# A change to a kernel

A Trainium2 kernel in raw Bass for eight cores. Each change is traced through the code before it is run; then its result is given, and at the end why.

## The reference

~~~python
import jax, jax.numpy as jnp
from jax import lax
import numpy as np
D_MODEL = 4096
BATCH = 4
SEQ = 2048
DEPTH = 1
MIX_WIDTH = D_MODEL
HEAD_DIM = 128
CONV_WIDTH = MIX_WIDTH // 2
GMLP_WIDTH = MIX_WIDTH - CONV_WIDTH
CONV_GROUPS = CONV_WIDTH // HEAD_DIM
GMLP_HEADS = GMLP_WIDTH // HEAD_DIM
CONV_K = 3
CHUNK = 128
D_FF = 4 * D_MODEL
IN_PROJ_WIDTH = 3 * CONV_WIDTH + 2 * GMLP_WIDTH
EPS = 1e-5
kernel_name = "hybrid_shortconv_gmlp_block"
def rmsnorm(x, g):
    xf = x.astype(jnp.float32)
    inv = lax.rsqrt(jnp.mean(xf * xf, axis=-1, keepdims=True) + EPS)
    return (xf * inv * g.astype(jnp.float32)).astype(x.dtype)
def short_conv_mixer(b_gate, c_gate, h_in, conv_w):
    h = c_gate * h_in
    S = h.shape[1]
    hp = jnp.pad(h, ((0, 0), (CONV_K - 1, 0), (0, 0)))
    y = conv_w[0] * hp[:, 0:S]
    for k in range(1, CONV_K):
        y = y + conv_w[k] * hp[:, k:k + S]
    return b_gate * y
def chunked_spatial_gating(u, v, spatial_w, spatial_b):
    bsz, S, _ = v.shape
    n_chunks = S // CHUNK
    causal = jnp.tril(jnp.ones((CHUNK, CHUNK), dtype=bool))
    w = jnp.where(causal[None], spatial_w, jnp.zeros((), spatial_w.dtype))
    vc = v.reshape(bsz, n_chunks, CHUNK, GMLP_HEADS, HEAD_DIM)
    s = jnp.einsum('hts,bcshd->bcthd', w, vc) + spatial_b.T[None, None, :, :, None]
    return u * s.reshape(bsz, S, GMLP_WIDTH)
def setup_inputs(seed: int = 0) -> dict:
    key = jax.random.key(seed)
    ks = jax.random.split(key, 13)
    f32 = jnp.float32
    x = jax.random.normal(ks[0], (BATCH, SEQ, D_MODEL), f32)
    mix_norm_g = 1.0 + 0.02 * jax.random.normal(ks[1], (DEPTH, D_MODEL), f32)
    w_in = jax.random.normal(ks[2], (DEPTH, D_MODEL, IN_PROJ_WIDTH), f32) * D_MODEL ** -0.5
    conv_w = jax.random.normal(ks[3], (DEPTH, CONV_K, CONV_WIDTH), f32) * CONV_K ** -0.5
    spatial_w = jax.random.normal(ks[4], (DEPTH, GMLP_HEADS, CHUNK, CHUNK), f32) * (0.5 * CHUNK ** -0.5)
    spatial_b = 1.0 + 0.02 * jax.random.normal(ks[5], (DEPTH, GMLP_HEADS, CHUNK), f32)
    conv_out_norm_g = 1.0 + 0.02 * jax.random.normal(ks[6], (DEPTH, CONV_WIDTH), f32)
    gmlp_out_norm_g = 1.0 + 0.02 * jax.random.normal(ks[7], (DEPTH, GMLP_WIDTH), f32)
    w_out = jax.random.normal(ks[8], (DEPTH, MIX_WIDTH, D_MODEL), f32) * MIX_WIDTH ** -0.5
    mlp_norm_g = 1.0 + 0.02 * jax.random.normal(ks[9], (DEPTH, D_MODEL), f32)
    w_up = jax.random.normal(ks[10], (DEPTH, D_MODEL, D_FF), f32) * D_MODEL ** -0.5
    w_down = jax.random.normal(ks[11], (DEPTH, D_FF, D_MODEL), f32) * D_FF ** -0.5
    final_norm_g = 1.0 + 0.02 * jax.random.normal(ks[12], (D_MODEL,), f32)
    return {"x": x, "mix_norm_g": mix_norm_g, "w_in": w_in, "conv_w": conv_w,
            "spatial_w": spatial_w, "spatial_b": spatial_b,
            "conv_out_norm_g": conv_out_norm_g, "gmlp_out_norm_g": gmlp_out_norm_g,
            "w_out": w_out, "mlp_norm_g": mlp_norm_g, "w_up": w_up, "w_down": w_down,
            "final_norm_g": final_norm_g}
def reference(x, mix_norm_g, w_in, conv_w, spatial_w, spatial_b, conv_out_norm_g,
              gmlp_out_norm_g, w_out, mlp_norm_g, w_up, w_down, final_norm_g):
    split_points = [CONV_WIDTH, 2 * CONV_WIDTH, 3 * CONV_WIDTH, 3 * CONV_WIDTH + GMLP_WIDTH]
    h = x
    for l in range(DEPTH):
        xn = rmsnorm(h, mix_norm_g[l])
        proj = jnp.einsum('bsd,de->bse', xn, w_in[l])
        b_gate, c_gate, h_in, u, v = jnp.split(proj, split_points, axis=-1)
        y_a = short_conv_mixer(b_gate, c_gate, h_in, conv_w[l])
        y_b = chunked_spatial_gating(jax.nn.gelu(u), jax.nn.gelu(v),
                                     spatial_w[l], spatial_b[l])
        y = jnp.concatenate([rmsnorm(y_a, conv_out_norm_g[l]),
                             rmsnorm(y_b, gmlp_out_norm_g[l])], axis=-1)
        h = h + jnp.einsum('bse,ed->bsd', y, w_out[l])
        xn = rmsnorm(h, mlp_norm_g[l])
        a = jnp.square(jax.nn.relu(jnp.einsum('bsd,df->bsf', xn, w_up[l])))
        h = h + jnp.einsum('bsf,fd->bsd', a, w_down[l])
    return rmsnorm(h, final_norm_g)
~~~

## The kernel

This version passes the check below. Parts that the changes do not touch are left out, as marked.

~~~python
import numpy as np
from contextlib import ExitStack
import concourse.bass as bass
import concourse.mybir as mybir
from concourse.bass_utils import run_bass_kernel_spmd
F32 = mybir.dt.float32
BF16 = mybir.dt.bfloat16
AF = mybir.ActivationFunctionType
ALU = mybir.AluOpType
AX = mybir.AxisListType
D = 4096
TOKC = 1024
H = 512
KC = 32
CW = 2048
DFF = 16384
EPS = 1e-5
NTT = 8
NW = 6
PB = 8192
class Tok:
    __slots__ = ("sem", "val")
    def __init__(self, sem, val):
        self.sem = sem
        self.val = val
class Buf:
    def __init__(self, name):
        self.name = name
        self.w = {}
        self.r = {}
        self.al = []
class Mem:
    def __init__(self):
        self.all = []
    def buf(self, name, lay, off, size):
        b = Buf(name)
        for lay2, o2, s2, b2 in self.all:
            if lay2 != lay and o2 < off + size and off < o2 + s2:
                b.al.append(b2)
                b2.al.append(b)
        self.all.append((lay, off, size, b))
        return b
class DmaSem:
    def __init__(self, sem):
        self.sem = sem
        self.val = 0
class Prog:
    def __init__(self, nc, es):
        self.nc = nc
        self.q = {e: [] for e in ("pe", "act", "dve", "pool", "sp")}
        self.sems = {}
        for e in ("pe", "act", "dve", "pool"):
            self.sems[e] = es.enter_context(nc.semaphore("c_" + e))
        self.cnt = {e: 0 for e in self.sems}
        self.waited = {}
    def wait(self, eng, tok):
        key = (eng, id(tok.sem))
        if self.waited.get(key, 0) >= tok.val:
            return
        self.waited[key] = tok.val
        sem, val = tok.sem, tok.val
        self.q[eng].append(lambda e: e.wait_ge(sem, val))
    def deps(self, eng, reads, writes, parts):
        need = {}
        def add(d):
            for k, t in d.items():
                if k not in need or need[k].val < t.val:
                    need[k] = t
# ... lines 69 to 77 left out
        for t in need.values():
            self.wait(eng, t)
    def commit(self, tok, reads, writes, parts):
        k = id(tok.sem)
        for b in reads:
            b.r[k] = tok
        for b in writes:
            b.w = {k: tok}
            b.r = {}
        for b in parts:
            b.w[k] = tok
    def op(self, eng, fn, reads=(), writes=(), parts=()):
        self.deps(eng, reads, writes, parts)
        self.cnt[eng] += 1
        sem = self.sems[eng]
        tok = Tok(sem, self.cnt[eng])
        self.q[eng].append(lambda e: fn(e).then_inc(sem, 1))
        self.commit(tok, reads, writes, parts)
        return tok
    def pe(self, fns, reads=(), writes=(), parts=()):
        self.deps("pe", reads, writes, parts)
        self.cnt["pe"] += 1
        sem = self.sems["pe"]
        tok = Tok(sem, self.cnt["pe"])
        for f in fns[:-1]:
            self.q["pe"].append(f)
        last = fns[-1]
        self.q["pe"].append(lambda e: last(e).then_inc(sem, 1))
        self.commit(tok, reads, writes, parts)
        return tok
    def dma(self, eng, dsem, fn, reads=(), writes=(), parts=()):
        self.deps(eng, reads, writes, parts)
        dsem.val += 16
        sem = dsem.sem
        tok = Tok(sem, dsem.val)
        self.q[eng].append(lambda e: fn(e).then_inc(sem, 16))
        self.commit(tok, reads, writes, parts)
        return tok
def build_nc():
    nc = bass.Bass("TRN2", target_bir_lowering=False)
    dt_in = lambda n, s: nc.dram_tensor(n, s, F32, kind="ExternalInput").ap()
# ... lines 119 to 128 left out
    sp_w = dt_in("sp_w", [16, 128, 128])
# ... lines 130 to 132 left out
    out = nc.dram_tensor("out", [TOKC, D], F32, kind="ExternalOutput").ap()
    h_d = nc.dram_tensor("h_d", [TOKC, D], F32, kind="Internal").ap()
    f_d = nc.dram_tensor("f_d", [TOKC, 2048], F32, kind="Internal").ap()
    a_d = nc.dram_tensor("a_d", [128, 128, TOKC], BF16, kind="Internal").ap()
    with ExitStack() as es:
        sb = lambda n, s, d: es.enter_context(nc.sbuf_tensor(n, s, d))
        X = sb("X", [128, KC * 514 + KC * 512], BF16)
        Y = sb("Y", [128, 16384], F32)
        WS = sb("WS", [128, NW * 4096], BF16)
        TMP = sb("TMP", [128, 6160], F32)
        WmT = sb("WmT", [128, 16 * 128], BF16)
        ident_f = sb("ident_f", [128, 128], F32)
        ident_b = sb("ident_b", [128, 128], BF16)
        ones_f = sb("ones_f", [128, 128], F32)
        biasr = sb("biasr", [128, 2 * 128], F32)
        convw = sb("convw", [128, 48], F32)
        gab = sb("gab", [128, 32], F32)
# ... lines 150 to 153 left out
        inv = sb("inv", [128, 48], F32)
        pst = [es.enter_context(nc.psum_tensor("ps%d" % i, [128, 512], F32)) for i in range(8)]
        P = Prog(nc, es)
        nsem = {"n": 0}
        def newsem():
            nsem["n"] += 1
            return DmaSem(es.enter_context(nc.semaphore("d%d" % nsem["n"])))
        XBO = KC * 514 * 2
        xv = [X[:, 0:KC * 514].rearrange("p (c t) -> p c t", t=514),
              X[:, KC * 514:].rearrange("p (c t) -> p c t", t=512)]
        MX, MY, MW, MT = Mem(), Mem(), Mem(), Mem()
        def xtok(half, kc, t0, n):
            o = (2 if half == 0 else 0) + t0
            return xv[half][:, kc, o:o + n]
        def yf(off, n):
            return Y[:, off // 4:off // 4 + n]
        def yb16(off, n):
            return Y[:, off // 4:off // 4 + n // 2].bitcast(BF16)
        def tf(off, n):
            return TMP[:, off // 4:off // 4 + n]
        def tb16(off, n):
            return TMP[:, off // 4:off // 4 + n // 2].bitcast(BF16)
        def wsf(off, n):
            return WS[:, off // 2:off // 2 + 2 * n].bitcast(F32)
        B_x1 = [MX.buf("x1_%d" % t, "x1", 0 if t < 4 else XBO, XBO if t < 4 else 32768) for t in range(NTT)]
        B_x1h = MX.buf("x1h", "x1", 0, XBO)
        B_x2 = [[MX.buf("x2_%d_%d" % (h, d), "x2", 0 if h == 0 else XBO, XBO if h == 0 else 32768)
                 for d in range(8)] for h in range(2)]
        B_acc = [[MX.buf("acc%d_%d" % (t, c), "acc", t * 8192 + c * 2048, 2048) for c in range(4)] for t in range(NTT)]
        acc = X[:, 0:32768].bitcast(F32).rearrange("p (t d) -> p t d", d=2048)
# ... lines 184 to 190 left out
        B_const = Buf("const")
        B_cw, B_gab, B_wm = Buf("cw"), Buf("gab"), Buf("wm")
        B_hs = [Buf("hs%d" % j) for j in range(16)]
        B_hd = [[Buf("hd%d_%d" % (t, c)) for c in range(8)] for t in range(NTT)]
        B_ad = [Buf("ad%d" % i) for i in range(8)]
        B_fd = [Buf("fd%d" % t) for t in range(NTT)]
        bk = {"n": 0}
        def bank():
            i = bk["n"] % 8
            bk["n"] += 1
            return pst[i], B_ps[i]
        conv_seq = [(j, 0) for j in range(4)] + [(j, 1) for j in range(4)] + [(j, None) for j in range(4, 16)]
        pieces = []
        for j, _ in conv_seq:
            pieces += [w_in[3 * j + k] for k in range(3)]
        for vb in range(4):
# ... lines 207 to 211 left out
        ws = {"issued": 0, "used": 0}
        def wissue(k=1):
            for _ in range(k):
                n = ws["issued"]
                if n >= len(pieces):
                    return
                ws["issued"] += 1
                s = n % NW
                src, dst = pieces[n], wslot[s]
                P.dma("pool", s_w[s], lambda e, src=src, dst=dst: e.dma_start(out=dst, in_=src), writes=[B_w[s]])
        def piece():
            n = ws["used"]
            assert n < ws["issued"]
            ws["used"] += 1
            return wslot[n % NW], B_w[n % NW]
        deferred = []
        def defer(n, fn):
            deferred.append([n, fn])
        def tick():
            ready = []
            for it in deferred:
                it[0] -= 1
            for it in list(deferred):
                if it[0] <= 0:
                    deferred.remove(it)
                    ready.append(it[1])
            for f in ready:
                f()
        def flush():
            while deferred:
                tick()
        grow = Y[0:2, 4096:8192]
        gbc = yf(16384, 4096)
        B_grow = MY.buf("grow", "grow", 16384, 16384)
        B_gbc = MY.buf("gbc", "pro", 16384, 16384)
        B_gbc.al.remove(B_grow)
        B_grow.al.remove(B_gbc)
        spw_f, spw_b = yf(0, 2048), yb16(8192, 2048)
        B_spw = MY.buf("spw", "pro", 0, 12288)
        par = yf(12288, 512)
        B_par = MY.buf("par", "pro", 12288, 2048)
        xst = [yf(32768, 4096), yf(49152, 4096),
               X[:, XBO // 2:XBO // 2 + 8192].bitcast(F32), X[:, XBO // 2 + 8192:XBO // 2 + 16384].bitcast(F32)]
        B_xst = [MY.buf("xs0", "pro", 32768, 16384), MY.buf("xs1", "pro", 49152, 16384),
                 MX.buf("xs2", "pro", XBO, 16384), MX.buf("xs3", "pro", XBO + 16384, 16384)]
        xslot = [0, 1, 2, 3, 0, 1, 0, 1]
        xn, junk = tb16(0, 4096), tb16(8192, 1024)
        B_xn, B_junk = MT.buf("xn", "pro", 0, 8192), MT.buf("junk", "pro", 8192, 2048)
        hst, hxn = wsf(4 * PB, 4096)[0:2, :], WS[0:2, 3 * 4096:4 * 4096]
        B_hst = MW.buf("hst", "pro", 4 * PB, 2 * PB)
        B_hxn = MW.buf("hxn", "pro", 3 * PB, PB)
        s_xs = [newsem() for _ in range(4)]
        s_one = [newsem() for _ in range(8)]
        P.dma("sp", s_one[0], lambda e: e.dma_start(out=hst, in_=xh), writes=[B_hst])
        P.dma("sp", s_one[1], lambda e: e.dma_start(out=grow, in_=mix_g.partition_broadcast(2)), writes=[B_grow])
        def xload(t):
            s = xslot[t]
            P.dma("sp", s_xs[s], lambda e, t=t, s=s: e.dma_start(out=xst[s], in_=x[t * 128:(t + 1) * 128, :]),
                  writes=[B_xst[s]])
        for t in range(4):
            xload(t)
        P.dma("act", s_one[2], lambda e: e.dma_start(out=par[0:48, 0:128],
                                                     in_=conv_w.rearrange("k (j p) -> (k j) p", p=128)), parts=[B_par])
        P.dma("act", s_one[3], lambda e: e.dma_start(out=par[0:16, 128:256],
                                                     in_=ga_d.rearrange("(j p) -> j p", p=128)), parts=[B_par])
        P.dma("act", s_one[4], lambda e: e.dma_start(out=par[0:16, 256:384],
                                                     in_=gb_d.rearrange("(j p) -> j p", p=128)), parts=[B_par])
        P.dma("act", s_one[5], lambda e: e.dma_start(out=spw_f.rearrange("p (h s) -> p h s", s=128),
                                                     in_=sp_w.rearrange("h t s -> t h s")), writes=[B_spw])
        P.op("dve", lambda e: e.memset(ones_f[:], 1.0), parts=[B_const])
        t_id = P.op("dve", lambda e: e.memset(ident_f[:], 0.0), parts=[B_const])
        P.op("pool", lambda e: e.affine_select(out=ident_f[:], in_=ident_f[:], pattern=[[-1, 128]],
                                               compare_op=ALU.not_equal, fill=1.0, base=0,
                                               channel_multiplier=1), writes=[B_const])
        P.op("dve", lambda e: e.tensor_copy(out=ident_b[:], in_=ident_f[:]), writes=[B_const])
        B_inv = Buf("inv")
        B_stx = [Buf("stx%d" % t) for t in range(9)]
        B_ix = [Buf("ix%d" % t) for t in range(9)]
        def x_stats(src, bsrc, t, n=128):
            for k in range(4):
                P.op("act", lambda e, k=k: e.activation(
                    out=junk[0:n, :], in_=src[0:n, k * 1024:(k + 1) * 1024], func=AF.Square,
                    accum_out=stx[0:n, t * 4 + k:t * 4 + k + 1]),
                    reads=[bsrc], writes=[B_junk], parts=[B_stx[t]])
            P.op("dve", lambda e: e.reduce_sum(out=inv[0:n, t:t + 1], in_=stx[0:n, t * 4:t * 4 + 4], axis=AX.X),
                 reads=[B_stx[t]], writes=[B_ix[t]])
            P.op("act", lambda e: e.activation(out=inv[0:n, t:t + 1], in_=inv[0:n, t:t + 1], func=AF.Sqrt,
                                               scale=1.0 / D, bias=EPS), reads=[B_ix[t]], writes=[B_ix[t]])
            P.op("dve", lambda e: e.reciprocal(out=inv[0:n, t:t + 1], in_=inv[0:n, t:t + 1]),
                 reads=[B_ix[t]], writes=[B_ix[t]])
        x_stats(hst, B_hst, 8, n=2)
        P.op("dve", lambda e: e.scalar_tensor_tensor(out=hxn, in0=hst, scalar=inv[0:2, 8:9], in1=grow,
                                                     op0=ALU.mult, op1=ALU.mult),
             reads=[B_hst, B_ix[8], B_grow], writes=[B_hxn])
        for k in range(8):
            b, bb = bank()
            P.pe([lambda e, b=b, k=k: e.matmul(b[:], lhsT=ones_f[0:1, :], rhs=grow[0:1, k * 512:(k + 1) * 512],
                                               start=True, stop=True)], reads=[B_grow, B_const], writes=[bb])
            P.op("act", lambda e, b=b, k=k: e.copy(out=gbc[:, k * 512:(k + 1) * 512], in_=b[:]),
                 reads=[bb], parts=[B_gbc, B_grow])
        b, bb = bank()
        fns = []
        hb16 = b[:].bitcast(BF16)
        for c in range(KC):
            fns.append(lambda e, c=c, hb16=hb16: e.transpose(out=hb16[:, c * 2:(c + 1) * 2],
                                                             in_=hxn[:, c * 128:(c + 1) * 128],
                                                             identity=ident_b[0:2, 0:2]))
        P.pe(fns, reads=[B_hxn, B_const], writes=[bb])
        P.op("dve", lambda e, hb16=hb16: e.tensor_copy(out=xv[0][:, :, 0:2],
                                                       in_=hb16[:, 0:64].rearrange("p (c t) -> p c t", t=2)),
             reads=[bb], writes=[B_x1h])
        b, bb = bank()
        P.pe([lambda e, b=b: e.transpose(out=b[:, 0:48], in_=par[0:48, 0:128], identity=ident_f[0:48, 0:48]),
              lambda e, b=b: e.transpose(out=b[:, 48:64], in_=par[0:16, 128:256], identity=ident_f[0:16, 0:16]),
              lambda e, b=b: e.transpose(out=b[:, 64:80], in_=par[0:16, 256:384], identity=ident_f[0:16, 0:16])],
             reads=[B_par, B_const], writes=[bb])
        P.op("dve", lambda e, b=b: e.tensor_copy(out=convw[:], in_=b[:, 0:48]), reads=[bb], writes=[B_cw])
        P.op("dve", lambda e, b=b: e.tensor_copy(out=gab[:], in_=b[:, 48:80]), reads=[bb], writes=[B_gab])
        def x_norm(t):
            src, bsrc = xst[xslot[t]], B_xst[xslot[t]]
            x_stats(src, bsrc, t)
            P.op("dve", lambda e: e.scalar_tensor_tensor(out=xn, in0=src, scalar=inv[:, t:t + 1], in1=gbc,
                                                         op0=ALU.mult, op1=ALU.mult),
                 reads=[bsrc, B_ix[t], B_gbc], writes=[B_xn])
        def x_turn(t):
            half, t0 = t // 4, (t % 4) * 128
            for f in range(4):
                b, bb = bank()
                b16 = b[:].bitcast(BF16)
                fns = []
                for i in range(8):
                    c = f * 8 + i
                    fns.append(lambda e, i=i, c=c, b16=b16: e.transpose(
                        out=b16[:, i * 128:(i + 1) * 128], in_=xn[:, c * 128:(c + 1) * 128], identity=ident_b[:]))
                P.pe(fns, reads=[B_xn, B_const], writes=[bb])
                o = (2 if half == 0 else 0) + t0
                dst = xv[half][:, f * 8:(f + 1) * 8, o:o + 128]
                srcp = b16.rearrange("p (c t) -> p c t", t=128)
                if f % 2 == 1:
                    P.op("act", lambda e, dst=dst, srcp=srcp: e.copy(out=dst, in_=srcp), reads=[bb], parts=[B_x1[t]])
                else:
                    P.op("dve", lambda e, dst=dst, srcp=srcp: e.tensor_copy(out=dst, in_=srcp),
                         reads=[bb], parts=[B_x1[t]])
        P.wait("pool", Tok(s_xs[2].sem, 16))
        for t in range(4):
            x_norm(t)
            x_turn(t)
            if t == 0:
                wissue(NW)
            if t < 2:
                xload(4 + t)
        def spatial_weights():
            P.op("pool", lambda e: e.affine_select(out=spw_f.rearrange("p (h s) -> p h s", s=128),
                                                   in_=spw_f.rearrange("p (h s) -> p h s", s=128),
                                                   pattern=[[0, 16], [-1, 128]], compare_op=ALU.is_ge,
                                                   fill=0.0, base=0, channel_multiplier=1), writes=[B_spw])
            P.op("dve", lambda e: e.tensor_copy(out=spw_b, in_=spw_f), reads=[B_spw], writes=[B_spw])
            for hf_ in range(2):
                b, bb = bank()
                b16 = b[:].bitcast(BF16)
                fns = []
                for i in range(8):
                    h = hf_ * 8 + i
                    fns.append(lambda e, i=i, h=h, b16=b16: e.transpose(
                        out=b16[:, i * 128:(i + 1) * 128], in_=spw_b[:, h * 128:(h + 1) * 128], identity=ident_b[:]))
                P.pe(fns, reads=[B_spw, B_const], writes=[bb])
                P.op("dve", lambda e, hf_=hf_, b16=b16: e.tensor_copy(
                    out=WmT[:, hf_ * 1024:(hf_ + 1) * 1024], in_=b16), reads=[bb], parts=[B_wm])
        spatial_weights()
        CO = 10240
        hfv = [tf(CO + i * 2056, 514) for i in range(2)]
        B_hf = [MT.buf("hf%d" % i, "conv", CO + i * 2056, 2056) for i in range(2)]
        t1 = [tf(CO + 4112 + i * 2048, 512) for i in range(2)]
        B_t1 = [MT.buf("t1_%d" % i, "conv", CO + 4112 + i * 2048, 2048) for i in range(2)]
        sq = tf(CO + 8208, 512)
        B_sq = MT.buf("sq", "conv", CO + 8208, 2048)
        SA = CO + 10256
        ssa = [tf(SA + i * 2048, 512) for i in range(2)]
# ... lines 390 to 392 left out
        def proj_group(wv, bw, half):
            b, bb = bank()
            fns = []
            for kc in range(KC):
                fns.append(lambda e, kc=kc, b=b: e.matmul(
                    b[:], lhsT=wv[:, kc * 128:(kc + 1) * 128], rhs=xtok(half, kc, 0, H),
                    start=(kc == 0), stop=(kc == KC - 1)))
            P.pe(fns, reads=[bw] + B_x1[half * 4:half * 4 + 4], writes=[bb])
            return b, bb
        def halo_group(wv, bw):
            b, bb = bank()
            fns = []
            for kc in range(KC):
                fns.append(lambda e, kc=kc, b=b: e.matmul(
                    b[:, 0:2], lhsT=wv[:, kc * 128:(kc + 1) * 128], rhs=xv[0][:, kc, 0:2],
                    start=(kc == 0), stop=(kc == KC - 1)))
            P.pe(fns, reads=[bw, B_x1h], writes=[bb])
            return b, bb
        def conv_c(j, half, wv, bw):
            b, bb = proj_group(wv, bw, half)
            P.op("act", lambda e: e.copy(out=hfv[half][:, 2:514], in_=b[:]), reads=[bb], writes=[B_hf[half]])
            if half == 0:
                b2, bb2 = halo_group(wv, bw)
                P.op("act", lambda e: e.copy(out=hfv[0][:, 0:2], in_=b2[:, 0:2]), reads=[bb2], parts=[B_hf[0]])
# ... lines 417 to 438 left out
        def conv_b(j, half, wv, bw):
            b, bb = proj_group(wv, bw, half)
            tv, bt = t1[half], B_t1[half]
            P.op("dve", lambda e: e.tensor_tensor(out=tv, in0=b[:], in1=tv, op=ALU.mult), reads=[bb], writes=[bt])
            P.op("act", lambda e: e.activation(out=yT[:, j, half * H:(half + 1) * H], in_=tv, func=AF.Copy,
                                               scale=gab[:, j:j + 1]), reads=[bt, B_gab], writes=[B_y[j][half]])
            P.op("act", lambda e: e.activation(out=sq, in_=tv, func=AF.Square), reads=[bt], writes=[B_sq])
            P.op("dve", lambda e: e.tensor_tensor(out=ssa[half], in0=ssa[half], in1=sq, op=ALU.add),
                 reads=[B_sq], writes=[B_ssa[half]])
        pro = [lambda: x_norm(4), lambda: x_turn(4), lambda: (xload(6), x_norm(5)), lambda: x_turn(5),
               lambda: (xload(7), x_norm(6)), lambda: x_turn(6), lambda: x_norm(7), lambda: x_turn(7)]
        for j, hsel in conv_seq:
            for fn in (conv_c, conv_h, conv_b):
                wv, bw = piece()
                for half in ((0, 1) if hsel is None else (hsel,)):
                    fn(j, half, wv, bw)
                    if pro:
                        pro.pop(0)()
                    tick()
                wissue()
        gv = tb16(0, 4096).rearrange("p (c n) -> p c n", n=512)
        B_gv = MT.buf("gv", "gm", 0, 8192)
        tbv = [tf(8192 + i * 2048, 512) for i in range(2)]
        B_tb = [MT.buf("tb%d" % i, "gm", 8192 + i * 2048, 2048) for i in range(2)]
        gu = [tf(12288 + i * 2048, 512) for i in range(2)]
        B_gu = [MT.buf("gu%d" % i, "gm", 12288 + i * 2048, 2048) for i in range(2)]
# ... lines 465 to 469 left out
        def bias_load(hd):
            s = hd % 2
            P.dma("sp", s_bias[s], lambda e: e.dma_start(out=biasr[:, s * 128:(s + 1) * 128],
                                                         in_=sp_b[hd].partition_broadcast(128)), writes=[B_bias[s]])
# ... lines 474 to 477 left out
        B_ia, B_ib = Buf("ia"), Buf("ib")
        def inv_tok(ss, bss, col, bout):
            b, bb = bank()
            fns = []
# ... lines 482 to 548 left out
        NU = 8
# ... lines 550 to 557 left out
        B_sth = [Buf("sth%d" % t) for t in range(NTT)]
        def un_load(dc, t):
            P.dma("sp", s_un[t], lambda e: e.dma_start(out=un[t], in_=x[t * 128:(t + 1) * 128,
                                                                      dc * 512:(dc + 1) * 512]), writes=[B_un[t]])
        def g2_load(dc):
            P.dma("sp", s_g2[dc % 2], lambda e: e.dma_start(
                out=g2[dc % 2], in_=mlp_g[dc * 512:(dc + 1) * 512].partition_broadcast(128)), writes=[B_g2[dc % 2]])
        def turn2(dc, t, xi):
            b, bb = bank()
            b16 = b[:].bitcast(BF16)
            fns = []
            for i in range(4):
                fns.append(lambda e, i=i: e.transpose(out=b16[:, i * 128:(i + 1) * 128],
                                                      in_=xb[xi][:, i * 128:(i + 1) * 128], identity=ident_b[:]))
            P.pe(fns, reads=[B_xb[xi], B_const], writes=[bb])
            half = t // 4
            o = (2 if half == 0 else 0) + (t % 4) * 128
            P.op("dve", lambda e: e.tensor_copy(out=xv[half][:, dc * 4:dc * 4 + 4, o:o + 128],
                                                in_=b16[:, 0:512].rearrange("p (c t) -> p c t", t=128)),
                 reads=[bb], parts=[B_x2[half][dc]])
# ... lines 578 to 580 left out
        for dc in range(8):
            for half in range(2):
                wp = [piece() for _ in range(2)]
                for t in range(NTT):
# ... lines 585 to 598 left out
                    if half == 1:
# ... lines 600 to 603 left out
                        bj, bbj = bank()
                        P.op("act", lambda e, t=t, dc=dc, bj=bj: e.activation(
                            out=bj[:], in_=un[t], func=AF.Square, accum_out=sth[:, t * 8 + dc:t * 8 + dc + 1]),
                            reads=[B_un[t]], writes=[bbj], parts=[B_sth[t]])
                        P.dma("sp", s_un[t], lambda e, t=t, dc=dc: e.dma_start(
                            out=h_d[t * 128:(t + 1) * 128, dc * 512:(dc + 1) * 512], in_=un[t]),
                            reads=[B_un[t]], writes=[B_hd[t][dc]])
                        if dc + 1 < 8:
                            un_load(dc + 1, t)
                        defer(1, lambda dc=dc, t=t, xi=xi: turn2(dc, t, xi))
                wissue(2)
                if half == 0 and dc + 1 < 8:
                    g2_load(dc + 1)
        flush()
        B_i2 = Buf("i2")
        P.op("dve", lambda e: e.tensor_reduce(out=inv[:, 32:40], in_=sth[:].rearrange("p (t c) -> p t c", c=8),
                                              axis=AX.X, op=ALU.add), reads=B_sth, writes=[B_i2])
        P.op("dve", lambda e: e.tensor_scalar(out=inv[:, 32:40], in0=inv[:, 32:40], scalar1=1.0 / D, scalar2=EPS,
                                              op0=ALU.mult, op1=ALU.add), reads=[B_i2], writes=[B_i2])
        P.op("dve", lambda e: e.reciprocal(out=inv[:, 32:40], in_=inv[:, 32:40]), reads=[B_i2], writes=[B_i2])
        NA = 6
# ... lines 625 to 631 left out
        def ab_load(kb):
            s = abn["n"] % 2
            abn["n"] += 1
            P.dma("sp", s_ab[s], lambda e: e.dma_start(
                out=ab[s], in_=a_d[kb * 16:(kb + 1) * 16].rearrange("c p t -> p c t")),
                reads=[B_ad[kb]], writes=[B_ab[s]])
        for f in range(128):
# ... lines 639 to 656 left out
            if f == 100:
                ab_load(0)
                ab_load(1)
        gf = tf(0, 4096)
        B_gf = MT.buf("gf", "down", 0, 16384)
        P.dma("act", s_one[6], lambda e: e.dma_start(out=gf, in_=fin_g.partition_broadcast(128)), writes=[B_gf])
        s_acc = [newsem() for _ in range(4)]
        s_fd = [newsem() for _ in range(NTT)]
        s_o = [newsem() for _ in range(NTT)]
        B_stf = [Buf("stf%d" % t) for t in range(NTT)]
        B_if = [Buf("if%d" % t) for t in range(NTT)]
        h_v = h_d.rearrange("(t p) d -> p t d", p=128)
        def acc_load(ch, c):
            col = ch * 2048 + c * 512
            P.dma("sp", s_acc[c], lambda e: e.dma_start(out=acc[:, :, c * 512:(c + 1) * 512],
                                                        in_=h_v[:, :, col:col + 512]),
                  reads=[B_hd[t][ch * 4 + c] for t in range(NTT)], writes=[B_acc[t][c] for t in range(NTT)])
        FS = [tf(16384, 2048)]
        B_fs = [MT.buf("fs0", "down", 16384, 8192)]
# ... lines 676 to 680 left out
        s_fs = [newsem() for _ in range(5)]
        def fs_load(t):
            s = t % 5
            P.dma("sp", s_fs[s], lambda e: e.dma_start(out=FS[s], in_=f_d[t * 128:(t + 1) * 128, :]),
                  reads=[B_fd[t]], writes=[B_fs[s]])
        def down_group(wp, blk, bblk, t, c, ch, last):
            b, bb = bank()
            fns = []
            for cc in range(16):
                wv = wp[cc // 8][0]
                fns.append(lambda e, cc=cc, b=b, wv=wv: e.matmul(
                    b[:], lhsT=blk[:, cc, t * 128:(t + 1) * 128], rhs=wv[:, (cc % 8) * 512:(cc % 8 + 1) * 512],
                    start=(cc == 0), stop=(cc == 15)))
            P.pe(fns, reads=[q[1] for q in wp] + [bblk], writes=[bb])
            dst = acc[:, t, c * 512:(c + 1) * 512]
            P.op("dve", lambda e: e.scalar_tensor_tensor(out=dst, in0=b[:], scalar=inv[:, 32 + t:33 + t], in1=dst,
                                                         op0=ALU.mult, op1=ALU.add),
                 reads=[bb, B_i2], writes=[B_acc[t][c]])
            if last:
                bj, bbj = bank()
                k = t * 8 + ch * 4 + c
                P.op("act", lambda e: e.activation(out=bj[:], in_=dst, func=AF.Square, accum_out=stf[:, k:k + 1]),
                     reads=[B_acc[t][c]], writes=[bbj], parts=[B_stf[t]])
        def finish(t):
            col = 40 + t
            P.op("dve", lambda e: e.reduce_sum(out=inv[:, col:col + 1], in_=stf[:, t * 8:t * 8 + 8], axis=AX.X),
                 reads=[B_stf[t]], writes=[B_if[t]])
            P.op("act", lambda e: e.activation(out=inv[:, col:col + 1], in_=inv[:, col:col + 1], func=AF.Sqrt,
                                               scale=1.0 / D, bias=EPS), reads=[B_if[t]], writes=[B_if[t]])
            P.op("dve", lambda e: e.reciprocal(out=inv[:, col:col + 1], in_=inv[:, col:col + 1]),
                 reads=[B_if[t]], writes=[B_if[t]])
            s = t % 5
            av = acc[:, t, :]
            P.op("dve", lambda e: e.scalar_tensor_tensor(out=FS[s], in0=FS[s], scalar=inv[:, col:col + 1],
                                                         in1=gf[:, 0:2048], op0=ALU.mult, op1=ALU.mult),
                 reads=[B_if[t], B_gf], writes=[B_fs[s]])
            P.dma("sp", s_fs[s], lambda e: e.dma_start(out=out[t * 128:(t + 1) * 128, 0:2048], in_=FS[s]),
                  reads=[B_fs[s]])
            P.op("dve", lambda e: e.scalar_tensor_tensor(out=av, in0=av, scalar=inv[:, col:col + 1],
                                                         in1=gf[:, 2048:4096], op0=ALU.mult, op1=ALU.mult),
                 reads=[B_if[t], B_gf], writes=B_acc[t])
            P.dma("sp", s_o[t], lambda e: e.dma_start(out=out[t * 128:(t + 1) * 128, 2048:4096], in_=av),
                  reads=B_acc[t])
            if t + 5 < NTT:
                fs_load(t + 5)
        for c in range(4):
            acc_load(0, c)
        for ch in range(2):
            for kb in range(8):
                n = ch * 8 + kb
                blk, bblk = ab[n % 2], B_ab[n % 2]
                last = kb == 7
# ... lines 733 to 746 left out
                if n + 2 < 16:
                    ab_load((n + 2) % 8)
                if last and ch == 1:
                    wp = [[piece() for _ in range(2)] for _ in range(2)]
                    for t in range(NTT):
                        for c in range(2):
                            down_group(wp[c], blk, bblk, t, 2 + c, ch, True)
                        finish(t)
        for d in s_fs + s_o:
            P.wait("sp", Tok(d.sem, d.val))
        with nc.Block() as block:
            @block.sync
            def _(e):
                for f in P.q["sp"]:
                    f(e)
            @block.gpsimd
            def _(e):
                for f in P.q["pool"]:
                    f(e)
            @block.tensor
            def _(e):
                for f in P.q["pe"]:
                    f(e)
            @block.scalar
            def _(e):
                for f in P.q["act"]:
                    f(e)
            @block.vector
            def _(e):
                for f in P.q["dve"]:
                    f(e)
# ... lines 778 to 823 left out
~~~

## The check

Each version is built for the chip and then run in the instruction-level simulator with its race detector on. The run must end, and the outputs must be finite and agree with the reference within bounds. A version can fail by a data race, a semaphore race, a deadlock, NaN or inf, wrong values, a read of memory that it has not written, or a refusal by the build. The simulator fills memory that was never written with NaN and refuses most reads of bytes that still belong to an earlier tile.

## Change 1, to the kernel above

~~~diff
--- before.py
+++ after.py
@@ -16,6 +16,7 @@
 DFF = 16384
 EPS = 1e-5
 NTT = 8
+NS = 8
 NW = 6
 PB = 8192
 class Tok:
@@ -199,7 +200,7 @@
             i = bk["n"] % 8
             bk["n"] += 1
             return pst[i], B_ps[i]
-        conv_seq = [(j, 0) for j in range(4)] + [(j, 1) for j in range(4)] + [(j, None) for j in range(4, 16)]
+        conv_seq = [(j, 0) for j in range(NS)] + [(j, 1) for j in range(NS)] + [(j, None) for j in range(NS, 16)]
         pieces = []
         for j, _ in conv_seq:
             pieces += [w_in[3 * j + k] for k in range(3)]
@@ -242,12 +243,11 @@
                 tick()
         grow = Y[0:2, 4096:8192]
         gbc = yf(16384, 4096)
-        B_grow = MY.buf("grow", "grow", 16384, 16384)
-        B_gbc = MY.buf("gbc", "pro", 16384, 16384)
-        B_gbc.al.remove(B_grow)
-        B_grow.al.remove(B_gbc)
+        B_grow = Buf("grow")
+        B_gbc = [MY.buf("gbc%d" % k, "pro", 16384 + k * 2048, 2048) for k in range(8)]
         spw_f, spw_b = yf(0, 2048), yb16(8192, 2048)
-        B_spw = MY.buf("spw", "pro", 0, 12288)
+        B_spw = MY.buf("spw", "pro", 0, 8192)
+        B_spb = MY.buf("spb", "pro", 8192, 4096)
         par = yf(12288, 512)
         B_par = MY.buf("par", "pro", 12288, 2048)
         xst = [yf(32768, 4096), yf(49152, 4096),
@@ -255,8 +255,10 @@
         B_xst = [MY.buf("xs0", "pro", 32768, 16384), MY.buf("xs1", "pro", 49152, 16384),
                  MX.buf("xs2", "pro", XBO, 16384), MX.buf("xs3", "pro", XBO + 16384, 16384)]
         xslot = [0, 1, 2, 3, 0, 1, 0, 1]
-        xn, junk = tb16(0, 4096), tb16(8192, 1024)
-        B_xn, B_junk = MT.buf("xn", "pro", 0, 8192), MT.buf("junk", "pro", 8192, 2048)
+        junk = tb16(8192, 1024)
+        xn = [tb16(0, 4096), yb16(0, 4096)]
+        B_xn = [MT.buf("xn0", "pro", 0, 8192), MY.buf("xn1", "pro2", 0, 8192)]
+        B_junk = MT.buf("junk", "pro", 8192, 2048)
         hst, hxn = wsf(4 * PB, 4096)[0:2, :], WS[0:2, 3 * 4096:4 * 4096]
         B_hst = MW.buf("hst", "pro", 4 * PB, 2 * PB)
         B_hxn = MW.buf("hxn", "pro", 3 * PB, PB)
@@ -270,14 +272,14 @@
                   writes=[B_xst[s]])
         for t in range(4):
             xload(t)
+        P.dma("act", s_one[5], lambda e: e.dma_start(out=spw_f.rearrange("p (h s) -> p h s", s=128),
+                                                     in_=sp_w.rearrange("h t s -> t h s")), writes=[B_spw])
         P.dma("act", s_one[2], lambda e: e.dma_start(out=par[0:48, 0:128],
                                                      in_=conv_w.rearrange("k (j p) -> (k j) p", p=128)), parts=[B_par])
         P.dma("act", s_one[3], lambda e: e.dma_start(out=par[0:16, 128:256],
                                                      in_=ga_d.rearrange("(j p) -> j p", p=128)), parts=[B_par])
         P.dma("act", s_one[4], lambda e: e.dma_start(out=par[0:16, 256:384],
                                                      in_=gb_d.rearrange("(j p) -> j p", p=128)), parts=[B_par])
-        P.dma("act", s_one[5], lambda e: e.dma_start(out=spw_f.rearrange("p (h s) -> p h s", s=128),
-                                                     in_=sp_w.rearrange("h t s -> t h s")), writes=[B_spw])
         P.op("dve", lambda e: e.memset(ones_f[:], 1.0), parts=[B_const])
         t_id = P.op("dve", lambda e: e.memset(ident_f[:], 0.0), parts=[B_const])
         P.op("pool", lambda e: e.affine_select(out=ident_f[:], in_=ident_f[:], pattern=[[-1, 128]],
@@ -299,51 +301,64 @@
                                                scale=1.0 / D, bias=EPS), reads=[B_ix[t]], writes=[B_ix[t]])
             P.op("dve", lambda e: e.reciprocal(out=inv[0:n, t:t + 1], in_=inv[0:n, t:t + 1]),
                  reads=[B_ix[t]], writes=[B_ix[t]])
-        x_stats(hst, B_hst, 8, n=2)
-        P.op("dve", lambda e: e.scalar_tensor_tensor(out=hxn, in0=hst, scalar=inv[0:2, 8:9], in1=grow,
-                                                     op0=ALU.mult, op1=ALU.mult),
-             reads=[B_hst, B_ix[8], B_grow], writes=[B_hxn])
-        for k in range(8):
+        def halo_norm():
+            x_stats(hst, B_hst, 8, n=2)
+            P.op("dve", lambda e: e.scalar_tensor_tensor(out=hxn, in0=hst, scalar=inv[0:2, 8:9], in1=grow,
+                                                         op0=ALU.mult, op1=ALU.mult),
+                 reads=[B_hst, B_ix[8], B_grow], writes=[B_hxn])
+        def halo_turn():
             b, bb = bank()
-            P.pe([lambda e, b=b, k=k: e.matmul(b[:], lhsT=ones_f[0:1, :], rhs=grow[0:1, k * 512:(k + 1) * 512],
-                                               start=True, stop=True)], reads=[B_grow, B_const], writes=[bb])
-            P.op("act", lambda e, b=b, k=k: e.copy(out=gbc[:, k * 512:(k + 1) * 512], in_=b[:]),
-                 reads=[bb], parts=[B_gbc, B_grow])
-        b, bb = bank()
-        fns = []
-        hb16 = b[:].bitcast(BF16)
-        for c in range(KC):
-            fns.append(lambda e, c=c, hb16=hb16: e.transpose(out=hb16[:, c * 2:(c + 1) * 2],
-                                                             in_=hxn[:, c * 128:(c + 1) * 128],
-                                                             identity=ident_b[0:2, 0:2]))
-        P.pe(fns, reads=[B_hxn, B_const], writes=[bb])
-        P.op("dve", lambda e, hb16=hb16: e.tensor_copy(out=xv[0][:, :, 0:2],
-                                                       in_=hb16[:, 0:64].rearrange("p (c t) -> p c t", t=2)),
-             reads=[bb], writes=[B_x1h])
-        b, bb = bank()
-        P.pe([lambda e, b=b: e.transpose(out=b[:, 0:48], in_=par[0:48, 0:128], identity=ident_f[0:48, 0:48]),
-              lambda e, b=b: e.transpose(out=b[:, 48:64], in_=par[0:16, 128:256], identity=ident_f[0:16, 0:16]),
-              lambda e, b=b: e.transpose(out=b[:, 64:80], in_=par[0:16, 256:384], identity=ident_f[0:16, 0:16])],
-             reads=[B_par, B_const], writes=[bb])
-        P.op("dve", lambda e, b=b: e.tensor_copy(out=convw[:], in_=b[:, 0:48]), reads=[bb], writes=[B_cw])
-        P.op("dve", lambda e, b=b: e.tensor_copy(out=gab[:], in_=b[:, 48:80]), reads=[bb], writes=[B_gab])
+            fns = []
+            hb16 = b[:].bitcast(BF16)
+            for c in range(KC):
+                fns.append(lambda e, c=c: e.transpose(out=hb16[:, c * 2:(c + 1) * 2],
+                                                      in_=hxn[:, c * 128:(c + 1) * 128],
+                                                      identity=ident_b[0:2, 0:2]))
+            P.pe(fns, reads=[B_hxn, B_const], writes=[bb])
+            P.op("dve", lambda e: e.tensor_copy(out=xv[0][:, :, 0:2],
+                                                in_=hb16[:, 0:64].rearrange("p (c t) -> p c t", t=2)),
+                 reads=[bb], writes=[B_x1h])
+        def gain_rows():
+            for k in range(8):
+                b, bb = bank()
+                P.pe([lambda e, b=b, k=k: e.matmul(b[:], lhsT=ones_f[0:1, :], rhs=grow[0:1, k * 512:(k + 1) * 512],
+                                                   start=True, stop=True)], reads=[B_grow, B_const], writes=[bb])
+                if k % 2 == 0:
+                    P.op("act", lambda e, b=b, k=k: e.copy(out=gbc[:, k * 512:(k + 1) * 512], in_=b[:]),
+                         reads=[bb], writes=[B_gbc[k]])
+                else:
+                    P.op("dve", lambda e, b=b, k=k: e.tensor_copy(out=gbc[:, k * 512:(k + 1) * 512], in_=b[:]),
+                         reads=[bb], writes=[B_gbc[k]])
+        def params():
+            b, bb = bank()
+            P.pe([lambda e: e.transpose(out=b[:, 0:48], in_=par[0:48, 0:128], identity=ident_f[0:48, 0:48]),
+                  lambda e: e.transpose(out=b[:, 48:64], in_=par[0:16, 128:256], identity=ident_f[0:16, 0:16]),
+                  lambda e: e.transpose(out=b[:, 64:80], in_=par[0:16, 256:384], identity=ident_f[0:16, 0:16])],
+                 reads=[B_par, B_const], writes=[bb])
+            P.op("dve", lambda e: e.tensor_copy(out=convw[:], in_=b[:, 0:48]), reads=[bb], writes=[B_cw])
+            P.op("dve", lambda e: e.tensor_copy(out=gab[:], in_=b[:, 48:80]), reads=[bb], writes=[B_gab])
         def x_norm(t):
             src, bsrc = xst[xslot[t]], B_xst[xslot[t]]
-            x_stats(src, bsrc, t)
-            P.op("dve", lambda e: e.scalar_tensor_tensor(out=xn, in0=src, scalar=inv[:, t:t + 1], in1=gbc,
+            xo, bxo = (xn[t % 2], B_xn[t % 2]) if t < 4 else (xn[0], B_xn[0])
+            P.op("dve", lambda e: e.scalar_tensor_tensor(out=xo, in0=src, scalar=inv[:, t:t + 1], in1=gbc,
                                                          op0=ALU.mult, op1=ALU.mult),
-                 reads=[bsrc, B_ix[t], B_gbc], writes=[B_xn])
+                 reads=[bsrc, B_ix[t]] + B_gbc, writes=[bxo])
         def x_turn(t):
             half, t0 = t // 4, (t % 4) * 128
+            xo, bxo = (xn[t % 2], B_xn[t % 2]) if t < 4 else (xn[0], B_xn[0])
+            banks = [bank() for _ in range(4)]
             for f in range(4):
-                b, bb = bank()
+                b, bb = banks[f]
                 b16 = b[:].bitcast(BF16)
                 fns = []
                 for i in range(8):
                     c = f * 8 + i
                     fns.append(lambda e, i=i, c=c, b16=b16: e.transpose(
-                        out=b16[:, i * 128:(i + 1) * 128], in_=xn[:, c * 128:(c + 1) * 128], identity=ident_b[:]))
-                P.pe(fns, reads=[B_xn, B_const], writes=[bb])
+                        out=b16[:, i * 128:(i + 1) * 128], in_=xo[:, c * 128:(c + 1) * 128], identity=ident_b[:]))
+                P.pe(fns, reads=[bxo, B_const], writes=[bb])
+            for f in range(4):
+                b, bb = banks[f]
+                b16 = b[:].bitcast(BF16)
                 o = (2 if half == 0 else 0) + t0
                 dst = xv[half][:, f * 8:(f + 1) * 8, o:o + 128]
                 srcp = b16.rearrange("p (c t) -> p c t", t=128)
@@ -352,20 +367,13 @@
                 else:
                     P.op("dve", lambda e, dst=dst, srcp=srcp: e.tensor_copy(out=dst, in_=srcp),
                          reads=[bb], parts=[B_x1[t]])
-        P.wait("pool", Tok(s_xs[2].sem, 16))
-        for t in range(4):
-            x_norm(t)
-            x_turn(t)
-            if t == 0:
-                wissue(NW)
-            if t < 2:
-                xload(4 + t)
         def spatial_weights():
             P.op("pool", lambda e: e.affine_select(out=spw_f.rearrange("p (h s) -> p h s", s=128),
                                                    in_=spw_f.rearrange("p (h s) -> p h s", s=128),
                                                    pattern=[[0, 16], [-1, 128]], compare_op=ALU.is_ge,
                                                    fill=0.0, base=0, channel_multiplier=1), writes=[B_spw])
-            P.op("dve", lambda e: e.tensor_copy(out=spw_b, in_=spw_f), reads=[B_spw], writes=[B_spw])
+            P.op("dve", lambda e: e.tensor_copy(out=spw_b, in_=spw_f), reads=[B_spw], writes=[B_spb])
+        def spatial_turn():
             for hf_ in range(2):
                 b, bb = bank()
                 b16 = b[:].bitcast(BF16)
@@ -374,10 +382,32 @@
                     h = hf_ * 8 + i
                     fns.append(lambda e, i=i, h=h, b16=b16: e.transpose(
                         out=b16[:, i * 128:(i + 1) * 128], in_=spw_b[:, h * 128:(h + 1) * 128], identity=ident_b[:]))
-                P.pe(fns, reads=[B_spw, B_const], writes=[bb])
+                P.pe(fns, reads=[B_spb, B_const], writes=[bb])
                 P.op("dve", lambda e, hf_=hf_, b16=b16: e.tensor_copy(
                     out=WmT[:, hf_ * 1024:(hf_ + 1) * 1024], in_=b16), reads=[bb], parts=[B_wm])
+        def stats(t):
+            x_stats(xst[xslot[t]], B_xst[xslot[t]], t)
+        gain_rows()
+        stats(0)
         spatial_weights()
+        P.wait("pool", Tok(s_xs[2].sem, 16))
+        wissue(3)
+        x_norm(0)
+        stats(1)
+        x_turn(0)
+        x_norm(1)
+        stats(2)
+        x_turn(1)
+        params()
+        x_norm(2)
+        stats(3)
+        x_turn(2)
+        x_norm(3)
+        halo_norm()
+        x_turn(3)
+        halo_turn()
+        wissue(3)
+        spatial_turn()
         CO = 10240
         hfv = [tf(CO + i * 2056, 514) for i in range(2)]
         B_hf = [MT.buf("hf%d" % i, "conv", CO + i * 2056, 2056) for i in range(2)]
@@ -445,15 +475,22 @@
             P.op("act", lambda e: e.activation(out=sq, in_=tv, func=AF.Square), reads=[bt], writes=[B_sq])
             P.op("dve", lambda e: e.tensor_tensor(out=ssa[half], in0=ssa[half], in1=sq, op=ALU.add),
                  reads=[B_sq], writes=[B_ssa[half]])
-        pro = [lambda: x_norm(4), lambda: x_turn(4), lambda: (xload(6), x_norm(5)), lambda: x_turn(5),
-               lambda: (xload(7), x_norm(6)), lambda: x_turn(6), lambda: x_norm(7), lambda: x_turn(7)]
+        def gated_load(t):
+            P.wait("sp", Tok(P.sems["pe"], P.cnt["pe"]))
+            xload(t)
+        pro = {0: lambda: xload(4), 3: lambda: gated_load(5), 5: lambda: stats(4), 6: lambda: x_norm(4),
+               7: lambda: x_turn(4), 8: lambda: (gated_load(6), stats(5)), 9: lambda: x_norm(5),
+               10: lambda: x_turn(5), 12: lambda: gated_load(7), 14: lambda: stats(6), 15: lambda: x_norm(6),
+               16: lambda: x_turn(6), 18: lambda: stats(7), 19: lambda: x_norm(7), 20: lambda: x_turn(7)}
+        gi = 0
         for j, hsel in conv_seq:
             for fn in (conv_c, conv_h, conv_b):
                 wv, bw = piece()
                 for half in ((0, 1) if hsel is None else (hsel,)):
                     fn(j, half, wv, bw)
-                    if pro:
-                        pro.pop(0)()
+                    if gi in pro:
+                        pro[gi]()
+                    gi += 1
                     tick()
                 wissue()
         gv = tb16(0, 4096).rearrange("p (c n) -> p c n", n=512)
@@ -609,8 +646,11 @@
                             out=h_d[t * 128:(t + 1) * 128, dc * 512:(dc + 1) * 512], in_=un[t]),
                             reads=[B_un[t]], writes=[B_hd[t][dc]])
                         if dc + 1 < 8:
-                            un_load(dc + 1, t)
+                            for t2 in ([t - 2] if 2 <= t < 7 else [5, 6] if t == 7 else []):
+                                un_load(dc + 1, t2)
                         defer(1, lambda dc=dc, t=t, xi=xi: turn2(dc, t, xi))
+                    if half == 0 and dc > 0 and t == 0:
+                        un_load(dc, 7)
                 wissue(2)
                 if half == 0 and dc + 1 < 8:
                     g2_load(dc + 1)
@@ -663,6 +703,7 @@
         s_acc = [newsem() for _ in range(4)]
         s_fd = [newsem() for _ in range(NTT)]
         s_o = [newsem() for _ in range(NTT)]
+        s_p = [newsem() for _ in range(NTT)]
         B_stf = [Buf("stf%d" % t) for t in range(NTT)]
         B_if = [Buf("if%d" % t) for t in range(NTT)]
         h_v = h_d.rearrange("(t p) d -> p t d", p=128)
@@ -701,6 +742,10 @@
                 k = t * 8 + ch * 4 + c
                 P.op("act", lambda e: e.activation(out=bj[:], in_=dst, func=AF.Square, accum_out=stf[:, k:k + 1]),
                      reads=[B_acc[t][c]], writes=[bbj], parts=[B_stf[t]])
+                if ch == 0 or c < 2:
+                    g0 = ch * 2048 + c * 512
+                    P.op("dve", lambda e: e.tensor_tensor(out=dst, in0=dst, in1=gf[:, g0:g0 + 512], op=ALU.mult),
+                         reads=[B_gf], writes=[B_acc[t][c]])
         def finish(t):
             col = 40 + t
             P.op("dve", lambda e: e.reduce_sum(out=inv[:, col:col + 1], in_=stf[:, t * 8:t * 8 + 8], axis=AX.X),
@@ -710,17 +755,21 @@
             P.op("dve", lambda e: e.reciprocal(out=inv[:, col:col + 1], in_=inv[:, col:col + 1]),
                  reads=[B_if[t]], writes=[B_if[t]])
             s = t % 5
-            av = acc[:, t, :]
-            P.op("dve", lambda e: e.scalar_tensor_tensor(out=FS[s], in0=FS[s], scalar=inv[:, col:col + 1],
-                                                         in1=gf[:, 0:2048], op0=ALU.mult, op1=ALU.mult),
-                 reads=[B_if[t], B_gf], writes=[B_fs[s]])
+            P.op("act", lambda e: e.activation(out=FS[s], in_=FS[s], func=AF.Copy, scale=inv[:, col:col + 1]),
+                 reads=[B_if[t]], writes=[B_fs[s]])
             P.dma("sp", s_fs[s], lambda e: e.dma_start(out=out[t * 128:(t + 1) * 128, 0:2048], in_=FS[s]),
                   reads=[B_fs[s]])
+            av = acc[:, t, 1024:2048]
             P.op("dve", lambda e: e.scalar_tensor_tensor(out=av, in0=av, scalar=inv[:, col:col + 1],
-                                                         in1=gf[:, 2048:4096], op0=ALU.mult, op1=ALU.mult),
-                 reads=[B_if[t], B_gf], writes=B_acc[t])
-            P.dma("sp", s_o[t], lambda e: e.dma_start(out=out[t * 128:(t + 1) * 128, 2048:4096], in_=av),
-                  reads=B_acc[t])
+                                                         in1=gf[:, 3072:4096], op0=ALU.mult, op1=ALU.mult),
+                 reads=[B_if[t], B_gf], writes=B_acc[t][2:4])
+            P.dma("act", s_o[t], lambda e: e.dma_start(out=out[t * 128:(t + 1) * 128, 3072:4096], in_=av),
+                  reads=B_acc[t][2:4])
+            au = acc[:, t, 0:1024]
+            P.op("act", lambda e: e.activation(out=au, in_=au, func=AF.Copy, scale=inv[:, col:col + 1]),
+                 reads=[B_if[t]], writes=B_acc[t][0:2])
+            P.dma("sp", s_p[t], lambda e: e.dma_start(out=out[t * 128:(t + 1) * 128, 2048:3072], in_=au),
+                  reads=B_acc[t][0:2])
             if t + 5 < NTT:
                 fs_load(t + 5)
         for c in range(4):
@@ -752,7 +801,7 @@
                         for c in range(2):
                             down_group(wp[c], blk, bblk, t, 2 + c, ch, True)
                         finish(t)
-        for d in s_fs + s_o:
+        for d in s_fs + s_o + s_p:
             P.wait("sp", Tok(d.sem, d.val))
         with nc.Block() as block:
             @block.sync
~~~

### Trace

**Step 1. The diff, hunk by hunk.**
- `NS = 8` replaces the 4 in `conv_seq`, so `pieces` grows.
- `B_grow` becomes a bare `Buf`. `B_gbc` becomes eight 2048-byte bufs. `B_spw` is split into spw (0..8192) and spb (8192..12288).
- `xn` becomes two buffers, TMP 0..8192 and Y 0..8192 (layout "pro2").
- The spw DMA moves ahead of the three par DMAs on the act queue.
- The prologue is cut into `halo_norm`, `halo_turn`, `gain_rows`, `params`, `stats` and `spatial_turn`. `x_turn` takes four banks first. Everything is reordered, with `wissue` split 3+3.
- `pro` becomes a dict keyed by `gi`, with `gated_load` waiting on PE.
- The `un_load` calls are delayed. `s_p` is added (8 semaphores).
- `down_group` pre-multiplies by `gf`. `finish` is split between ACT and DVE, and the final wait includes `s_p`.

**Step 2. grow under gbc.** `grow = Y[0:2, 4096:8192]` occupies the bytes of `gbc` on partitions 0 and 1, with no alias recorded. Can a gbc copy destroy gains not yet read?
- k=0: the matmul reads `grow[0:1, 0:512]` and the ACT copy, which has `reads=[bb]`, follows it.
- k=1: columns 512..1023, the DVE copy after its matmul. k=7: columns 3584..4095.
- Each copy touches only columns its own matmul has read. The grow DMA precedes matmul k (`reads=[B_grow, B_const]`), so the two writes are ordered through the PE semaphore.

`halo_norm` now reads `in1=grow` after the overwrite. The bytes hold 1.0 times the row 0 gain, which equals the broadcast row. For the order against the ACT copies, `halo_norm` comes on DVE after `x_norm(0)`, whose `reads=[bsrc, B_ix[t]] + B_gbc` takes the ACT and DVE tokens of all eight pieces. That wait covers the later DVE read.

Later writers of Y 16384..32768 wait for the gbc readers. The last of these is `x_norm(7)` on DVE, with a higher count than `halo_norm`, so the missing grow alias costs nothing.

**Step 3. xn1 over spw.** `yb16(0, 4096)` is bytes 0..8192 of Y, where `spw_f` lives. The layouts differ ("pro" and "pro2"), so `Mem.buf` links them. The order of calls is `spatial_weights()` (pool select, then DVE copy to `spw_b` with `writes=[B_spb]`), then `x_norm(1)`. The copy's read is recorded in B_spw.r, the select's write in B_spw.w. `spw_b` at 8192..12288 does not meet xn1 and survives until `spatial_turn`, which reads `B_spb`. par at 12288 is also clear.

Slots: t=0 xn0, t=1 xn1, t=2 xn0, t=3 xn1, and t≥4 always xn0. `x_norm` and `x_turn` use the same expression. `x_norm(2)` waits for the PE reads of `x_turn(0)`.

**Step 4. NS=8 and yT.** Where yT begins is in left-out lines. The passing code writes j=0 and j=1 while x tiles still load at 32768 and 49152 and while gbc is in use, and 16 heads of 2048 bytes fit from 0. On that base j=0..7 ends at 16384, exactly where gbc begins. First trip: conv_b j=0, gi=2, writes bytes 0..1024 after the xn1 readers. j=4 and 5 meet spb, read already by `spatial_turn`; j=6 meets par, read by `params`. j=8 first comes at gi 48, after `x_norm(7)` at gi 19. Nothing live is overwritten.

**Step 5. The pro table.** Half 0 takes gi 0..23; half 1 starts at gi 24, needing B_x1[4..7].
- t=4: load 0, stats 5, norm 6, turn 7.
- t=5: load 3, stats 8, norm 9, turn 10.
- t=6: load 8 into slot 0, after norm 4 at gi 6; stats 14, norm 15, turn 16.
- t=7: load 12 into slot 1, after norm 5 at gi 9; stats 18, norm 19, turn 20.

All keys are below 24 and none is skipped. `x_turn(4)` writes the region of xs2 and xs3, whose last readers, norm 2 and norm 3, came before and are linked by alias.

Can the `gated_load` wait cycle? It waits for `P.cnt["pe"]` at that moment. At gi 3 those PE entries need x tiles 0..3 and weights from the pool queue. At gi 8 they include `x_turn(4)`, fed by the load at gi 0. At gi 12 they include `x_turn(5)`, whose load was queued at gi 3. No PE work waited for needs a later SP entry.

**Step 6. Weight slots.** The first `wissue(3)` fills slots 0..2. hxn is slot 3 and hst slots 4 and 5, so neither is touched before the second `wissue(3)`, which follows `halo_turn` and waits on those readers. `used` stays behind `issued`: 6 are out before gi 0. conv pieces become 72 instead of 60, both multiples of 6. Pool waits for `s_xs[2]` at 16, and that semaphore has a single increment.

**Step 7. Banks.** `gain_rows` uses banks 0..7 and `x_turn(0)` 0..3. Four are taken at once of eight, with B_ps deps on the PE write, so no bank is reused inside the call. conv_h is left out; the banks per call are the same number as before. The carry has `B_hs` for 16 heads, enough for eight outstanding.

**Step 8. un_load.** In half 1: t=2 loads 0, t=3 loads 1, t=6 loads 4, t=7 loads 5 and 6. un 7 is loaded at `half == 0 and dc > 0 and t == 0`, before the t=7 trip of that dc. Each comes after the h_d store of the same tile, and `writes=[B_un[t]]` waits for that store's token, so two DMAs never share `s_un[t]` in flight. dc=7 loads nothing for 8, and dc=7 gets its tile 7.

**Step 9. Final norm.** The square sum is taken before the gain: ACT reads dst, then the DVE multiply has `writes=[B_acc[t][c]]` and waits for that read. ch 0 uses g0=0..1536 and ch 1 with c 0,1 uses 2048 and 2560. c 2,3 are excluded and get `gf[:, 3072:4096]` in `finish`. f_d's contents then carry the gain, and FS is scaled by inv only. Every column has one gain and one inv. The f_d store is left out, but it must come after the last group; its B_acc read then waits for the multiply.

ACT Copy with a `[128,1]` scale is a form the Trainium skill's ScalarE page allows, and SBUF operands are legal. The act-queue DMA waits for the DVE result, which waits only for inv and finished groups, so ACT and DVE do not block each other. Out ranges 0:2048, 2048:3072 and 3072:4096 tile the row. `s_p` is in the final wait. Eight more semaphores stay below the 256 on the core, of which some are reserved, by the visible count.

**Step 10. Weighing.** No fault was met. The riskiest new access is `halo_norm` reading grow after the gbc copies, closed by `reads=[bsrc, B_ix[t]] + B_gbc` in `x_norm(0)` and equal values. What remains open is the left-out yT placement and conv_h. The forecast is a pass.

Verdict before the run: it passes the check (chance of passing: 88 in 100).

### Result

The version passed the check. It also gave the right result on a Trainium2 chip.

## Why change 1 passed

A near version gave wrong values:

~~~text
output 0 (4, 2048, 4096): relative error 2.724e-01 (under 2e-2 is asked for); farthest at (1, 1536, 3696): -0.8066716194152832 for 1.708960771560669
~~~

From that version to this one:

~~~diff
--- before.py
+++ after.py
@@ -340,5 +340,5 @@
         def x_norm(t):
             src, bsrc = xst[xslot[t]], B_xst[xslot[t]]
-            xo, bxo = xn[t % 2], B_xn[t % 2]
+            xo, bxo = (xn[t % 2], B_xn[t % 2]) if t < 4 else (xn[0], B_xn[0])
             P.op("dve", lambda e: e.scalar_tensor_tensor(out=xo, in0=src, scalar=inv[:, t:t + 1], in1=gbc,
                                                          op0=ALU.mult, op1=ALU.mult),
@@ -346,5 +346,5 @@
         def x_turn(t):
             half, t0 = t // 4, (t % 4) * 128
-            xo, bxo = xn[t % 2], B_xn[t % 2]
+            xo, bxo = (xn[t % 2], B_xn[t % 2]) if t < 4 else (xn[0], B_xn[0])
             banks = [bank() for _ in range(4)]
             for f in range(4):
@@ -392,5 +392,5 @@
         spatial_weights()
         P.wait("pool", Tok(s_xs[2].sem, 16))
-        wissue(4)
+        wissue(3)
         x_norm(0)
         stats(1)
@@ -407,5 +407,5 @@
         x_turn(3)
         halo_turn()
-        wissue(2)
+        wissue(3)
         spatial_turn()
         CO = 10240
~~~

Two storage reuses could most easily have broken, and the `al` links do not protect against either. They order accesses, but they do not keep contents alive.

First, `xn[1]` is Y bytes 0..8192. The new order turns it for the last time in `x_turn(3)`, before any `conv_b`. The term `if t < 4 else (xn[0], B_xn[0])` keeps tiles 5 and 7 out of it. In the near version `x_norm(5)` at gi 9 writes there after `conv_b` for j=0, 1, 2 (gi 2, 5, 8). If yT starts at Y byte 0 (its lines are left out), those half-0 results are lost.

Second, `hxn` is weight slot 3. `wissue(3)` fills slots 0 to 2, and slots 3 to 5 come only after `halo_turn()`. With `wissue(4)`, piece 3, the `conv_c` weight of j=1, lands first and `halo_norm` then overwrites its partitions 0 and 1. Half 0 of j=1 uses the damaged weight.

The message gives 2.724e-01, finite. Its farthest point, row 1536, is probably local token 512, the first of half 1. A spoilt carry out of half 0 of j=1 fits that; the sharding and `conv_h` are not printed. Each fault alone was not run.

The rule comes from the code. The old kernel had one `xn` in TMP and called `wissue(NW)` after the halo work.

The trace in hindsight. The forecast was right. Step 6 decided the slot question: "neither is touched before the second `wissue(3)`". Steps 3 and 4 covered the other one, with "t≥4 always xn0" and the `conv_b` write "after the xn1 readers", though they did not spell out that a later `x_norm(5)` would erase finished results. Recounted: 60 and 72 conv pieces, half 0 at gi 0..23, j=8 first at gi 48. Step 4 rested on a guessed yT base, step 7 on unseen `conv_h` lines, and step 9 on the left-out f_d store. The pass supports them in effect without showing those lines. Step 10 named `halo_norm` reading grow as the riskiest access; the near run points at `xn[1]` and slot 3 instead.

To carry over. When prologue work is reordered around borrowed storage (a second buffer in a result area, a temporary in a weight slot), check for each borrower that its last read comes before the owner's first write; overlap tracking that only orders accesses will let the borrower overwrite live data.
